# Hybrid trunk with pooling, stick-breaking attention, short convolution and adaptive RMSNorm

A Trainium2 kernel in Tile, and a series of changes to it. Each change is traced through the code, then its result is given.

The kernel keeps the activations transposed in eight `[P, S]` tiles `self.x` and runs two layers, each made of an adaptive norm, a projection, a mixer and an output projection. Weights stream in as units: `load_upto` starts a DMA into a `raw` tile, and `split_upto` divides it into a high part `whi` and a low part `wlo`, so that three matmuls in `mm3` stand for one fp32 product. PE and SP keep the order of the code under `manual_schedule`, and most ScalarE, VectorE and GpSimd work is scheduled freely, ordered by the tracked reads and writes of each tile. PSUM is shared between three `m` banks and five `z` banks. Each tag has a fixed number of slots, so the first write of a new tile waits for the readers of the tile whose slot it takes.

## The reference

~~~python
import jax, jax.numpy as jnp
from jax import lax
import numpy as np
D_MODEL = 1024
BATCH = 1
SEQ = 512
DEPTH = 2
EXPAND = 2
D_INNER = EXPAND * D_MODEL
D_POOL = D_INNER // 2
D_SB = D_INNER - D_POOL
POOL_WINDOWS = (2, 4, 8, 16)
N_POOL_GROUPS = len(POOL_WINDOWS)
POOL_GROUP = D_POOL // N_POOL_GROUPS
SB_HEAD_DIM = 64
SB_HEADS = D_SB // SB_HEAD_DIM
SB_BLOCK = 128
CONV_WIDTH = 3
D_CONV = D_INNER
D_IN_EVEN = D_POOL + 3 * D_SB + D_INNER
D_IN_ODD = 3 * D_CONV + D_INNER
N_EVEN = (DEPTH + 1) // 2
N_ODD = DEPTH // 2
EPS = 1e-6
kernel_name = "hybrid_pool_stickbreak_shortconv_adaln"
def rmsnorm(x, g):
    xf = x.astype(jnp.float32)
    y = xf * lax.rsqrt(jnp.mean(xf * xf, axis=-1, keepdims=True) + EPS)
    return (y * g.astype(jnp.float32)).astype(x.dtype)
def adaln_params(c, w, b):
    m = jax.nn.silu(c) @ w + b
    shift, scale, gate = jnp.split(m, 3, axis=-1)
    return shift[:, None, :], scale[:, None, :], gate[:, None, :]
def pool_mixer(u, w_grp, scale):
    bsz, s, _ = u.shape
    uf = u.astype(jnp.float32)
    cs = jnp.cumsum(uf, axis=1)
    pos = jnp.arange(s, dtype=jnp.float32)
    outs = []
    for gi, w in enumerate(POOL_WINDOWS):
        sl = slice(gi * POOL_GROUP, (gi + 1) * POOL_GROUP)
        cg = cs[..., sl]
        prev = jnp.pad(cg, ((0, 0), (w, 0), (0, 0)))[:, :s]
        count = jnp.minimum(pos + 1.0, float(w))[None, :, None]
        outs.append((cg - prev) / count - uf[..., sl])
    p = jnp.stack(outs, axis=2).astype(u.dtype)
    y = jnp.einsum('bsgc,gcd->bsgd', p, w_grp).reshape(bsz, s, D_POOL)
    return y * scale
def stick_breaking_attention(q, k, v):
    bsz, s, _, _ = q.shape
    qh, kh, vh = (jnp.swapaxes(t, 1, 2) for t in (q, k, v))
    inv_sqrt = 1.0 / np.sqrt(SB_HEAD_DIM).astype(np.float32)
    outs = []
    for blk in range(s // SB_BLOCK):
        q0 = blk * SB_BLOCK
        end = q0 + SB_BLOCK
        qb = qh[:, :, q0:end]
        kb = kh[:, :, :end]
        vb = vh[:, :, :end]
        z = jnp.einsum('bhqd,bhkd->bhqk', qb, kb).astype(jnp.float32) * inv_sqrt
        q_pos = jnp.arange(q0, end)[:, None]
        k_pos = jnp.arange(end)[None, :]
        causal = k_pos < q_pos
        log_fail = jnp.where(causal, -jax.nn.softplus(z), 0.0)
        after = lax.cumsum(log_fail, axis=3, reverse=True) - log_fail
        a = jnp.where(causal, jnp.exp(jax.nn.log_sigmoid(z) + after), 0.0)
        outs.append(jnp.einsum('bhqk,bhkd->bhqd', a.astype(vb.dtype), vb))
    o = jnp.concatenate(outs, axis=2)
    return jnp.swapaxes(o, 1, 2).reshape(bsz, s, SB_HEADS * SB_HEAD_DIM)
def even_mixer(h, w_in, pool_w, pool_scale, w_out):
    bsz, s, _ = h.shape
    proj = h @ w_in
    u_pool, q, k, v, gate = jnp.split(
        proj, [D_POOL, D_POOL + D_SB, D_POOL + 2 * D_SB, D_POOL + 3 * D_SB], axis=-1)
    y_pool = pool_mixer(u_pool, pool_w, pool_scale)
    shp = (bsz, s, SB_HEADS, SB_HEAD_DIM)
    y_sb = stick_breaking_attention(q.reshape(shp), k.reshape(shp), v.reshape(shp))
    y = jnp.concatenate([y_pool, y_sb], axis=-1) * jax.nn.silu(gate)
    return y @ w_out
def odd_mixer(h, w_in, conv_w, conv_b, w_out):
    s = h.shape[1]
    proj = h @ w_in
    gb, gc, u, gate = jnp.split(proj, [D_CONV, 2 * D_CONV, 3 * D_CONV], axis=-1)
    u = gc * u
    up = jnp.pad(u, ((0, 0), (CONV_WIDTH - 1, 0), (0, 0)))
    conv = conv_b + sum(up[:, j:j + s] * conv_w[j] for j in range(CONV_WIDTH))
    y = gb * conv * jax.nn.silu(gate)
    return y @ w_out
def setup_inputs(seed: int = 0) -> dict:
    key = jax.random.key(seed)
    ks = jax.random.split(key, 16)
    f32 = jnp.float32
    D = D_MODEL
    nrm = lambda k, shp, sc: jax.random.normal(k, shp, f32) * sc
    return {
        "x": nrm(ks[0], (BATCH, SEQ, D), 1.0),
        "c": nrm(ks[1], (BATCH, D), 1.0),
        "norm_g": 1.0 + nrm(ks[2], (DEPTH, D), 0.02),
        "ada_w": nrm(ks[3], (DEPTH, D, 3 * D), 0.1 * D ** -0.5),
        "ada_b": nrm(ks[4], (DEPTH, 3 * D), 0.01),
        "even_w_in": nrm(ks[5], (N_EVEN, D, D_IN_EVEN), D ** -0.5),
        "pool_w": nrm(ks[6], (N_EVEN, N_POOL_GROUPS, POOL_GROUP, POOL_GROUP), POOL_GROUP ** -0.5),
        "pool_scale": 1.0 + nrm(ks[7], (N_EVEN, D_POOL), 0.02),
        "even_w_out": nrm(ks[8], (N_EVEN, D_INNER, D), D_INNER ** -0.5),
        "odd_w_in": nrm(ks[9], (N_ODD, D, D_IN_ODD), D ** -0.5),
        "conv_w": nrm(ks[10], (N_ODD, CONV_WIDTH, D_CONV), CONV_WIDTH ** -0.5),
        "conv_b": nrm(ks[11], (N_ODD, D_CONV), 0.01),
        "odd_w_out": nrm(ks[12], (N_ODD, D_INNER, D), D_INNER ** -0.5),
        "final_g": 1.0 + nrm(ks[13], (D,), 0.02),
    }
def reference(x, c, norm_g, ada_w, ada_b, even_w_in, pool_w, pool_scale, even_w_out,
              odd_w_in, conv_w, conv_b, odd_w_out, final_g):
    for i in range(DEPTH):
        shift, scale, gate = adaln_params(c, ada_w[i], ada_b[i])
        h = rmsnorm(x, norm_g[i]) * (1.0 + scale) + shift
        j = i // 2
        if i % 2 == 0:
            y = even_mixer(h, even_w_in[j], pool_w[j], pool_scale[j], even_w_out[j])
        else:
            y = odd_mixer(h, odd_w_in[j], conv_w[j], conv_b[j], odd_w_out[j])
        x = x + ((1.0 + gate) * y).astype(x.dtype)
    return rmsnorm(x, final_g)
_drawn_inputs = setup_inputs
def setup_inputs(seed=0):
    import zlib
    import numpy as np
    out = dict(_drawn_inputs(seed))
    spreads = {}
    factors = {'ada_b': 2.971, 'pool_scale': 19.607, 'conv_b': 25.831, 'final_g': 7.533}
    for name, (base, spread) in spreads.items():
        noise = np.random.default_rng([zlib.crc32(name.encode()), seed]).standard_normal(out[name].shape)
        drawn = base * np.exp(spread * noise) if base else spread * noise
        out[name] = __import__('jax').numpy.asarray(drawn.astype(out[name].dtype))
    for name, factor in factors.items():
        out[name] = (out[name] * factor).astype(out[name].dtype)
    return out
~~~

## The kernel

This version passes the check below.

~~~python
from contextlib import ExitStack
import concourse.bass as bass
import concourse.tile as tile
from concourse import mybir
from concourse.masks import make_identity
F32 = mybir.dt.float32
F32R = mybir.dt.float32r
AF = mybir.ActivationFunctionType
ALU = mybir.AluOpType
PSUM = bass.MemoryType.PSUM
PE = mybir.EngineType.PE
ACT = mybir.EngineType.Activation
DVE = mybir.EngineType.DVE
POOL = mybir.EngineType.Pool
SP = mybir.EngineType.SP
P = 128
S = 512
D = 1024
KT = D // P
EPS = 1e-6
WINDOWS = (2, 4, 8, 16)
PAD = 16
C_G = 0
C_B = 16
C_PS = 64
C_CW = 72
C_CB = 120
C_FG = 136
C_INV = 144
N_CST = 160
class Trunk:
    def __init__(self, ctx, tc, io):
        self.tc, self.nc, self.io = tc, tc.nc, io
        pool = lambda name, bufs, **kw: ctx.enter_context(tc.tile_pool(name=name, bufs=bufs, **kw))
        self.c1 = pool("c1", 1)
        self.wp = pool("wp", 2)
        self.yp = pool("yp", 9)
        self.ap = pool("ap", 1)
        self.tp = pool("tp", 2)
        self.pm = pool("pm", 3, space=PSUM)
        self.pz = pool("pz", 5, space=PSUM)
        self.units = []
        self.loaded = 0
        self.split_done = 0
        self.used = 0
    def t512(self, tag, n=S, bufs=2):
        return self.tp.tile([P, n], F32, tag=tag, name=tag, bufs=bufs)
    def hilo(self, hi, lo, src, eng=None):
        self.nc.scalar.copy(out=hi, in_=src)
        (eng or self.nc.vector).tensor_tensor(out=lo, in0=src, in1=hi.bitcast(F32), op=ALU.subtract)
    def add_unit(self, src, cols=1024, lo_eng=None):
        self.units.append(dict(src=src, cols=cols, lo_eng=lo_eng, dst=None))
        return len(self.units) - 1
    def load_upto(self, n):
        while self.loaded < min(n, len(self.units)):
            u = self.units[self.loaded]
            u["raw"] = self.wp.tile([P, 1024], F32, tag="raw", name="raw", bufs=3)
            self.nc.sync.dma_start(u["raw"][:, : u["cols"]], u["src"])
            self.loaded += 1
    def split_upto(self, n):
        while self.split_done < min(n, len(self.units)):
            self.load_upto(self.split_done + 1)
            u = self.units[self.split_done]
            c = u["cols"]
            if u["dst"] is None:
                hi = self.wp.tile([P, 1024], F32R, tag="whi", name="whi", bufs=3)
                lo = self.wp.tile([P, 1024], F32R, tag="wlo", name="wlo", bufs=3)
            else:
                hi, lo = u["dst"]
            self.hilo(hi[:, :c], lo[:, :c], u["raw"][:, :c], u["lo_eng"])
            u["w"] = (hi, lo)
            self.split_done += 1
    def next_unit(self, ahead=2):
        i = self.used
        self.split_upto(i + 1)
        self.load_upto(i + 3)
        self.split_upto(i + 1 + ahead)
        self.load_upto(i + 4)
        self.used += 1
        return self.units[i]["w"]
    def ada_load(self, layer, part, kt, early=None):
        if early is not None:
            raw = early[:, (2 * kt + part) % 4]
        else:
            raw = self.wp.tile([P, 1024], F32, tag="araw", name="araw", bufs=3)
        self.nc.sync.dma_start(raw, self.io["ada"][layer, part * KT + kt])
        return raw
    def ada_dot(self, layer, part, kt, raw, ordered=False):
        nc = self.nc
        col = self.adacol(layer, part, kt)
        b = C_B + layer * 24 + part * KT + kt
        ins = nc.vector.tensor_tensor_reduce(
            raw, raw, self.cbc, 1.0, self.cst[:, b : b + 1], ALU.mult, ALU.add, col
        )
        if ordered:
            self.tc.keep_in_program_order(ins)
        if part == 1:
            nc.vector.scalar_tensor_tensor(
                col, col, 1.0, self.cst[:, C_G + layer * 8 + kt : C_G + layer * 8 + kt + 1], ALU.add, ALU.mult
            )
        elif part == 2:
            nc.vector.tensor_scalar_add(col, col, 1.0)
    def ada_next(self, n):
        for _ in range(min(n, len(self.ada_rest))):
            a = self.ada_rest.pop(0)
            self.ada_dot(*a, self.ada_load(*a), True)
    def adacol(self, layer, part, kt):
        i = layer * 24 + part * KT + kt
        return self.ada[:, i : i + 1]
    def square(self, kt, sl, out=None):
        sq = self.t512("t") if out is None else out
        n = sl.stop - sl.start
        self.nc.scalar.activation(sq[:, :n], self.x[kt][:, sl], AF.Square)
        return sq
    def colsum(self, ps, t, first, last):
        self.nc.tensor.matmul(ps, self.ones, t, start=first, stop=last)
    def rstd(self, ps, rs, sl):
        nc = self.nc
        n = sl.stop - sl.start
        y = rs[:, sl]
        nc.scalar.activation(y, ps, AF.Abs_reciprocal_sqrt, bias=self.eps, scale=1.0 / D)
        v = self.t512("sgp")[:, :n]
        r = self.t512("sgp")[:, :n]
        nc.scalar.activation(r, y, AF.Square)
        if n == S:
            nc.scalar.activation(v, ps, AF.Identity, bias=self.heps, scale=-0.5 / D)
        else:
            nc.vector.tensor_scalar(v, ps, -0.5 / D, -0.5 * EPS, ALU.mult, ALU.add)
        nc.vector.tensor_tensor(out=r, in0=r, in1=v, op=ALU.mult)
        nc.vector.scalar_tensor_tensor(y, r, 1.5, y, ALU.add, ALU.mult)
        return y
    def warm(self, n):
        ps = self.zbank()
        for _ in range(n):
            self.nc.tensor.matmul(ps, self.zero[:, :P], self.zero, start=True, stop=True)
    def preload_rsqrt(self, after):
        n = after.shape[0]
        self.nc.scalar.activation(self.junk[:n], after, AF.Abs_reciprocal_sqrt, bias=self.eps[:n], scale=0.0)
    def h_scale(self, layer, kt, rstd, sl):
        t = self.t512("t")[:, : sl.stop - sl.start]
        self.nc.vector.scalar_tensor_tensor(
            t, self.x[kt][:, sl], self.adacol(layer, 1, kt), rstd, ALU.mult, ALU.mult
        )
        return t
    def h_hi(self, layer, kt, t, sl):
        self.nc.scalar.activation(self.hh[kt][:, sl], t, AF.Identity, bias=self.adacol(layer, 0, kt))
    def h_lo(self, layer, kt, t, sl):
        self.nc.vector.scalar_tensor_tensor(
            self.hl[kt][:, sl], t, self.adacol(layer, 0, kt), self.hh[kt][:, sl].bitcast(F32), ALU.add, ALU.subtract
        )
    def make_h(self, layer, kt, rstd, sl):
        t = self.h_scale(layer, kt, rstd, sl)
        self.h_hi(layer, kt, t, sl)
        self.h_lo(layer, kt, t, sl)
    def mm3(self, ps, wh, wl, xh, xl, first, last):
        mm = self.nc.tensor.matmul
        mm(ps, wh, xh, start=first, stop=False)
        mm(ps, wh, xl, start=False, stop=False)
        mm(ps, wl, xh, start=False, stop=last)
    def mtile(self):
        wh, wl = self.next_unit()
        ps = self.pm.tile([P, S], F32, tag="m", name="m")
        for k in range(KT):
            c = slice(k * P, (k + 1) * P)
            self.mm3(ps, wh[:, c], wl[:, c], self.hh[k], self.hl[k], k == 0, k == KT - 1)
        return ps
    def ytile(self):
        return (
            self.yp.tile([P, S], F32R, tag="yh", name="yh"),
            self.yp.tile([P, S], F32R, tag="yl", name="yl"),
        )
    def silu_ps(self, ps, tag):
        sg = self.t512(tag)
        self.nc.scalar.activation(sg, ps, AF.Sigmoid)
        self.nc.vector.tensor_tensor(out=sg, in0=sg, in1=ps, op=ALU.mult)
        return sg
    def out_mm(self, ps, w, ys, ks, sl=slice(0, S), n=8):
        wh, wl = w
        for k in ks:
            c = slice(k * P, (k + 1) * P)
            yh, yl = ys[k]
            self.mm3(ps[:, sl], wh[:, c], wl[:, c], yh[:, sl], yl[:, sl], k == 0, k == n - 1)
    def x_add(self, layer, mt, ps, sl=slice(0, S)):
        x = self.x[mt][:, sl]
        self.nc.vector.scalar_tensor_tensor(x, ps[:, sl], self.adacol(layer, 2, mt), x, ALU.mult, ALU.add)
    def mbank(self):
        return self.pm.tile([P, S], F32, tag="m", name="m")
    def zbank(self):
        return self.pz.tile([P, S], F32, tag="z", name="zb")
    def outproj(self, layer, ys, hook=None):
        for mt in range(8):
            w = self.next_unit()
            ps = self.mbank()
            self.out_mm(ps, w, ys, range(8))
            self.x_add(layer, mt, ps)
            if hook:
                hook(mt)
    def outproj_norm(self, layer, ys, late=None):
        acc = []
        full, ha, hb = slice(0, S), slice(0, 256), slice(256, S)
        def post(mt, ps):
            self.x_add(layer, mt, ps)
            if mt == 0:
                acc.append(self.square(mt, full, self.t512("yt", bufs=1)))
            else:
                sq = self.square(mt, full)
                self.nc.vector.tensor_tensor(out=acc[0], in0=acc[0], in1=sq, op=ALU.add)
        first = 0
        if late:
            w0, w1 = self.next_unit(), self.next_unit(1)
            p0, p1 = self.mbank(), self.mbank()
            early = (0, 1, 4, 5, 6)
            self.out_mm(p0, w0, ys, early)
            late()
            self.out_mm(p1, w1, ys, early)
            for ks in ((2, 3), (7,)):
                self.out_mm(p0, w0, ys, ks)
                self.out_mm(p1, w1, ys, ks)
            post(0, p0)
            post(1, p1)
            first = 2
        for mt in range(first, 6):
            w = self.next_unit()
            ps = self.mbank()
            self.out_mm(ps, w, ys, range(8))
            post(mt, ps)
        w6, w7 = self.next_unit(), self.next_unit()
        p6, p7 = self.mbank(), self.mbank()
        self.out_mm(p6, w6, ys, range(8), ha)
        self.x_add(layer, 6, p6, ha)
        s6 = self.square(6, ha, self.t512("u0", S + PAD, 1))
        self.out_mm(p7, w7, ys, range(8), ha)
        self.x_add(layer, 7, p7, ha)
        s7 = self.square(7, ha, self.t512("u1", S + PAD, 1))
        sa = self.zbank()[:, :256]
        self.out_mm(p6, w6, ys, range(5), hb)
        self.colsum(sa, acc[0][:, ha], True, False)
        self.colsum(sa, s6[:, :256], False, False)
        self.colsum(sa, s7[:, :256], False, True)
        self.out_mm(p6, w6, ys, range(5, 8), hb)
        rs = self.t512("u", S + PAD, 1)
        ra = self.rstd(sa, rs, ha)
        self.x_add(layer, 6, p6, hb)
        s6b = self.square(6, hb, self.t512("u0", S + PAD, 1))
        self.out_mm(p7, w7, ys, range(8), hb)
        self.x_add(layer, 7, p7, hb)
        s7b = self.square(7, hb, self.t512("u1", S + PAD, 1))
        def second():
            sb = self.zbank()[:, :256]
            self.colsum(sb, acc[0][:, hb], True, False)
            self.colsum(sb, s6b[:, :256], False, False)
            self.colsum(sb, s7b[:, :256], False, True)
            return self.rstd(sb, rs, hb)
        return ra, second
    def qk_post(self, ps, which):
        nc = self.nc
        lo_half, hi_half = slice(0, 64), slice(64, 128)
        ap = self.ap
        if which == "q":
            qe = ap.tile([P, S], F32R, tag="qe", name="qe")
            qo = ap.tile([P, S], F32R, tag="qo", name="qo")
            nc.scalar.copy(out=qe[lo_half], in_=ps[lo_half])
            nc.scalar.copy(out=qo[hi_half], in_=ps[hi_half])
            nc.vector.tensor_tensor(out=qe[hi_half], in0=ps[lo_half], in1=qe[lo_half].bitcast(F32), op=ALU.subtract)
            nc.vector.tensor_tensor(out=qo[lo_half], in0=ps[hi_half], in1=qo[hi_half].bitcast(F32), op=ALU.subtract)
            self.q = (qe, qo)
        else:
            ks = []
            for own, oth, s in ((lo_half, hi_half, "e"), (hi_half, lo_half, "o")):
                kh = ap.tile([P, S], F32R, tag="kh" + s, name="kh" + s)
                kl = self.kl[s]
                nc.scalar.copy(out=kh[own], in_=ps[own])
                nc.scalar.copy(out=kh[oth], in_=ps[own])
                nc.vector.tensor_tensor(out=kl[own], in0=ps[own], in1=kh[own].bitcast(F32), op=ALU.subtract)
                ks.append((kh, kl))
            self.k = ks
    ZOFF = {3: 0, 2: 512, 0: 896, 1: 1024}
    TOFF = {0: 0, 1: 512, 3: 896, 2: 1024}
    def attn_z(self, par):
        nc = self.nc
        q = self.q[par]
        kh, kl = self.k[par]
        sw = self.ap.tile([P, 1280], F32, tag="s", name="s", bufs=2)
        fw = self.ap.tile([P, 1280], F32, tag="f", name="f", bufs=2)
        for blocks in ((3,), (2, 0), (1,)):
            ps = self.pz.tile([P, S], F32, tag="z", name="z")
            o0 = self.ZOFF[blocks[0]]
            for i in blocks:
                n = (i + 1) * P
                o = self.ZOFF[i] - o0
                qs = q[:, i * P : (i + 1) * P]
                nc.tensor.matmul(ps[:, o : o + n], qs, kh[:, :n], start=True, stop=False)
                nc.tensor.matmul(ps[:, o : o + n], qs, kl[:, :n], start=False, stop=True)
            w = sum((i + 1) * P for i in blocks)
            nc.scalar.activation(fw[:, o0 : o0 + w], ps[:, :w], AF.Sigmoid, scale=-0.125)
            nc.scalar.activation(sw[:, o0 : o0 + w], ps[:, :w], AF.Sigmoid, scale=0.125)
            for i in blocks:
                n = (i + 1) * P
                o = self.ZOFF[i]
                d = slice(o + i * P, o + n)
                nc.gpsimd.affine_select(
                    out=sw[:, d], in_=sw[:, d], pattern=[[-1, P]], compare_op=ALU.is_gt,
                    fill=0.0, base=0, channel_multiplier=1,
                )
                r = fw[:, o : o + n][:, ::-1]
                nc.vector.tensor_tensor_scan(r, r, self.mask[:, S - n :][:, ::-1], 1.0, ALU.mult, ALU.max)
        nc.vector.tensor_tensor(out=sw[:, :1279], in0=sw[:, :1279], in1=fw[:, 1:], op=ALU.mult)
        return sw
    def attn_t(self, sw):
        nc = self.nc
        ah = self.ap.tile([P, 1280], F32R, tag="ah", name="ah")
        al = self.ap.tile([P, 1280], F32R, tag="al", name="al")
        for cols in ((0,), (1, 3), (2,)):
            ps = self.pz.tile([P, S], F32, tag="z", name="z")
            o0 = self.TOFF[cols[0]]
            for kb in cols:
                for i in range(kb, 4):
                    so = self.ZOFF[i] + kb * P
                    do = self.TOFF[kb] + (i - kb) * P - o0
                    nc.tensor.transpose(ps[:, do : do + P], sw[:, so : so + P], self.ident)
            w = sum((4 - kb) * P for kb in cols)
            self.hilo(ah[:, o0 : o0 + w], al[:, o0 : o0 + w], ps[:, :w])
        return ah, al
    def attn_av(self, head, a):
        vs = self.vs
        ps = self.pm.tile([P, S], F32, tag="m", name="av")
        c = (head % 8) * P
        for n, t in enumerate(a):
            for kb in range(4):
                o = self.TOFF[kb]
                w = (4 - kb) * P
                self.nc.tensor.matmul(
                    ps[:, kb * P :], vs[:, kb, c : c + P], t[:, o : o + w],
                    start=(n == 0 and kb == 0), stop=(n == 1 and kb == 3),
                )
        return ps
    def av_post(self, par, ps, yt):
        nc = self.nc
        own = slice(0, 64) if par == 0 else slice(64, 128)
        oth = slice(64, 128) if par == 0 else slice(0, 64)
        nc.scalar.copy(out=yt[own], in_=ps[oth])
        nc.vector.tensor_tensor(out=yt[own], in0=ps[own], in1=yt[own], op=ALU.add)
    def v_post(self, ps, tb):
        nc = self.nc
        d = self.vs[:, tb].rearrange("p (g c) -> p g c", c=256)
        sp = ps.rearrange("p (g c) -> p g c", c=128)
        nc.scalar.copy(out=d[:, :, 0:64], in_=sp[:, :, 0:64])
        nc.scalar.copy(out=d[:, :, 192:256], in_=sp[:, :, 64:128])
        nc.vector.tensor_tensor(
            out=d[:, :, 64:128], in0=sp[:, :, 0:64], in1=d[:, :, 0:64].bitcast(F32), op=ALU.subtract
        )
        nc.vector.tensor_tensor(
            out=d[:, :, 128:192], in0=sp[:, :, 64:128], in1=d[:, :, 192:256].bitcast(F32), op=ALU.subtract
        )
    def pool_u(self, ps, j):
        nc = self.nc
        w = WINDOWS[j // 2]
        N = S + PAD
        u = self.t512("u", N, 1)
        nc.gpsimd.memset(u[:, :PAD], 0.0)
        nc.scalar.copy(out=u[:, PAD:], in_=ps)
        s, sh, n = u, 1, 0
        while sh < w:
            nx = self.t512("u%d" % (n % 2), N, 1)
            lo = 2 * sh - 1
            nc.vector.tensor_tensor(out=nx[:, lo:], in0=s[:, lo:], in1=s[:, lo - sh : N - sh], op=ALU.add)
            s, sh, n = nx, sh * 2, n + 1
        p = self.t512("t2")
        nc.vector.scalar_tensor_tensor(p, s[:, PAD:], 1.0 / w, u[:, PAD:], ALU.mult, ALU.subtract)
        inv = self.cst[:, C_INV : C_INV + w]
        nc.vector.tensor_tensor(out=s[:, PAD : PAD + w], in0=s[:, PAD : PAD + w], in1=inv, op=ALU.mult)
        nc.vector.tensor_tensor(out=p[:, :w], in0=s[:, PAD : PAD + w], in1=u[:, PAD : PAD + w], op=ALU.subtract)
        h, l = self.ytile()
        self.hilo(h, l, p)
        return h, l
    def pool_group(self, g, ps_in, sgs):
        nc = self.nc
        ys = []
        wh, wl = self.next_unit()
        for m in range(2):
            ps = self.zbank()
            for k in range(2):
                c = slice(k * 256 + m * P, k * 256 + (m + 1) * P)
                self.mm3(ps, wh[:, c], wl[:, c], ps_in[k][0], ps_in[k][1], k == 0, k == 1)
            t = self.t512("t")
            j = 2 * g + m
            nc.vector.scalar_tensor_tensor(
                t, ps, self.cst[:, C_PS + j : C_PS + j + 1], sgs[m], ALU.mult, ALU.mult
            )
            y = self.ytile()
            self.hilo(y[0], y[1], t)
            ys.append(y)
        return ys
    def run(self):
        nc, io, tc = self.nc, self.io, self.tc
        c1 = self.c1
        self.crow = self.wp.tile([P, 1024], F32, tag="araw", name="crow", bufs=3)[0:1]
        nc.sync.dma_start(self.crow, io["c"])
        self.x = [c1.tile([P, S], F32, name="x%d" % k) for k in range(KT)]
        for k in range(KT):
            nc.sync.dma_start(self.x[k], io["x"][k])
        self.ident = c1.tile([P, P], F32, name="ident")
        make_identity(nc, self.ident)
        self.ones = c1.tile([P, P], F32, name="ones")
        nc.vector.memset(self.ones, 1.0)
        self.zero = self.ap.tile([P, S], mybir.dt.bfloat16, tag="ah", name="zero")
        nc.gpsimd.memset(self.zero, 0.0)
        self.mask = c1.tile([P, S], mybir.dt.bfloat16, name="mask")
        nc.vector.memset(self.mask, 0.0)
        nc.gpsimd.affine_select(
            out=self.mask[:, S - P :], in_=self.mask[:, S - P :], pattern=[[-1, P]], compare_op=ALU.is_gt,
            fill=1.0, base=0, channel_multiplier=1,
        )
        small = c1.tile([P, 52], F32, name="small")
        self.ada, self.eps, self.heps, self.junk = small[:, :48], small[:, 48:49], small[:, 49:50], small[:, 50:51]
        nc.vector.memset(self.eps, EPS)
        nc.vector.memset(self.heps, -0.5 * EPS)
        self.cst = c1.tile([P, N_CST], F32, name="cst")
        self.cbc = c1.tile([P, D], F32, name="cbc")
        self.hh = [c1.tile([P, S], F32R, name="hh%d" % k) for k in range(KT)]
        self.hl = [c1.tile([P, S], F32R, name="hl%d" % k) for k in range(KT)]
        with tc.manual_schedule(engines={PE, SP}):
            self.layer0()
            self.layer1()
    POOLS = (6, 7, 4, 5, 2, 3, 0, 1)
    def plan_l0(self):
        io = self.io
        for k in range(KT):
            self.add_unit(io["w0s"][k], 896, self.nc.gpsimd)
        self.seq = []
        base = {"u": 0, "q": 8, "k": 16, "gp": 24, "ga": 32}
        def m(kind, j):
            self.seq.append((kind, j))
            self.add_unit(io["w0m"][base[kind] + j])
        def pg(g):
            self.seq.append(("pg", g))
            self.add_unit(io["pw"][g], 512)
        for p in range(8):
            if p:
                m("q", p), m("k", p)
                if p in (2, 4):
                    pg(self.POOLS[p - 1] // 2)
                m("ga", p)
            m("u", self.POOLS[p])
            if p == 7:
                pg(1)
            m("gp", self.POOLS[p])
            if p == 4:
                self.seq.append(("v", 1))
                for i in range(4):
                    self.add_unit(io["w0v"][i])
                self.seq.append(("out", 0))
                for mt in range(8):
                    self.add_unit(io["w0o"][mt, 0])
        pg(0)
        self.seq.append(("out", 1))
        for mt in range(8):
            self.add_unit(io["w0o"][mt, 1])
    def start(self):
        nc, io = self.nc, self.io
        full = slice(0, S)
        crow = self.crow
        sg = self.ap.tile([P, 1024], F32, tag="s", name="csg", bufs=2)[0:1]
        nc.scalar.activation(sg, crow, AF.Sigmoid)
        self.preload_rsqrt(sg[0:1, 0:1])
        nc.vector.tensor_tensor(out=crow, in0=crow, in1=sg, op=ALU.mult)
        self.warm(12)
        pc = [self.mbank() for _ in range(2)]
        for i in range(2):
            nc.tensor.matmul(pc[i], self.ones[0:1, :], crow[:, i * 512 : (i + 1) * 512], start=True, stop=True)
        ps = self.zbank()
        sqs = [self.ap.tile([P, 2, S], F32, tag="sf"[i % 2], name="sq", bufs=2) for i in range(4)]
        for k in range(KT):
            sq = self.square(k, full, sqs[k // 2][:, k % 2])
            if k in (0, 2, 4):
                acc = sq
            elif k < 7:
                (nc.gpsimd if k < 4 else nc.vector).tensor_tensor(out=acc, in0=acc, in1=sq, op=ALU.add)
            if k in (1, 3, 6, 7):
                self.colsum(ps, acc if k < 7 else sq, k == 1, k == 7)
        self.warm(14)
        for i in range(2):
            nc.scalar.copy(out=self.cbc[:, i * 512 : (i + 1) * 512], in_=pc[i])
        nc.sync.dma_start(self.cst, io["cst"])
        ring = self.ap.tile([P, 4, 1024], F32, tag="vs", name="ring")
        raws = {}
        def load(part, k):
            if k < KT:
                raws[part, k] = self.ada_load(0, part, k, ring)
        def dot(part, k):
            if k < KT:
                self.ada_dot(0, part, k, raws[part, k])
        load(1, 0), load(0, 0)
        self.load_upto(1)
        load(1, 1), load(0, 1)
        self.load_upto(2)
        dot(1, 0)
        dot(0, 0)
        rstd = self.rstd(ps, self.t512("u", S + PAD, 1), full)
        pv = [self.zbank() for _ in range(4)]
        pq = [self.zbank(), self.mbank(), self.mbank()]
        for k in range(KT):
            t = self.h_scale(0, k, rstd, full)
            if k:
                dot(0, k)
            self.split_upto(k + 1)
            self.h_hi(0, k, t, full)
            dot(1, k + 1)
            self.h_lo(0, k, t, full)
            load(1, k + 2), load(0, k + 2)
            self.load_upto(k + 3)
            wh, wl = self.next_unit(0)
            f, l = k == 0, k == KT - 1
            mm = nc.tensor.matmul
            tok = [slice(tb * P, (tb + 1) * P) for tb in range(4)]
            col = [slice(512 + i * P, 512 + (i + 1) * P) for i in range(3)]
            hh, hl = self.hh[k], self.hl[k]
            for n, (h, w) in enumerate(((hh, wh), (hl, wh), (hh, wl))):
                for ps, c in zip(pv, tok):
                    mm(ps, h[:, c], w[:, :512], start=f and n == 0, stop=l and n == 2)
                for ps, c in zip(pq, col):
                    mm(ps, w[:, c], h, start=f and n == 0, stop=l and n == 2)
        return pv, pq
    def layer0(self):
        nc, io = self.nc, self.io
        self.plan_l0()
        self.plan_l1()
        with self.tc.manual_schedule(engines={ACT, DVE, POOL}):
            pv, pq = self.start()
        self.vs = self.ap.tile([P, 4, 1024], F32R, tag="vs", name="vs")
        self.kl = {}
        for e, z in (("e", slice(64, P)), ("o", slice(0, 64))):
            self.kl[e] = self.ap.tile([P, S], F32R, tag="kl" + e, name="kl" + e)
            nc.vector.memset(self.kl[e][z].bitcast(F32), 0.0)
        self.qk_post(pq[0], "q")
        self.qk_post(pq[1], "k")
        for tb in range(2):
            self.v_post(pv[tb], tb)
        sga = {0: self.silu_ps(pq[2], "sga")}
        for tb in range(2, 4):
            self.v_post(pv[tb], tb)
        self.ada_rest = [(0, 2, k) for k in range(KT)] + [(1, pt, k) for pt in range(3) for k in range(KT)]
        ya, yp, pin, sgp = {}, {}, {}, {}
        st = {}
        def tr(p, par):
            st["a"] = self.attn_t(st.pop(("s", p, par)))
        def av(p, par):
            if par == 0:
                st["yt"] = self.t512("yt", bufs=1)
            aps = self.attn_av(2 * p + par, st["a"])
            self.av_post(par, aps, st["yt"])
            if par == 1:
                t = self.t512("t")
                nc.vector.tensor_tensor(out=t, in0=st["yt"], in1=sga.pop(p), op=ALU.mult)
                ya[p] = self.ytile()
                self.hilo(ya[p][0], ya[p][1], t)
        def z(p, par):
            st[("s", p, par)] = self.attn_z(par)
        p = 0
        for kind, j in self.seq:
            if kind == "q":
                p = j
                self.qk_post(self.mtile(), "q")
                tr(j - 1, 0)
            elif kind == "k":
                self.qk_post(self.mtile(), "k")
                av(j - 1, 0)
                tr(j - 1, 1)
            elif kind == "pg":
                yp[2 * j], yp[2 * j + 1] = self.pool_group(
                    j, (pin[2 * j], pin[2 * j + 1]), (sgp[2 * j], sgp[2 * j + 1])
                )
                if j == 1:
                    tr(7, 0)
            elif kind == "ga":
                sga[j] = self.silu_ps(self.mtile(), "sga")
                z(j, 0)
            elif kind == "u":
                pin[j] = self.pool_u(self.mtile(), j)
                if p == 0:
                    z(0, 0)
                else:
                    z(p, 1)
                    av(p - 1, 1)
            elif kind == "gp":
                sgp[j] = self.silu_ps(self.mtile(), "sgp")
                if p == 0:
                    z(0, 1)
                elif p == 7:
                    av(7, 0)
                    tr(7, 1)
            elif kind == "v":
                self.vs = self.ap.tile([P, 4, 1024], F32R, tag="vs", name="vs")
                pv = [self.zbank() for _ in range(4)]
                for i in range(4):
                    self.ada_next(2)
                    wh, wl = self.next_unit()
                    for kk in range(2):
                        k = 2 * i + kk
                        wc = slice(kk * 512, (kk + 1) * 512)
                        for tb in range(4):
                            c = slice(tb * P, (tb + 1) * P)
                            self.mm3v(
                                pv[tb], self.hh[k][:, c], self.hl[k][:, c], wh[:, wc], wl[:, wc], k == 0, k == KT - 1
                            )
                for tb in range(4):
                    self.v_post(pv[tb], tb)
            else:
                if j == 0:
                    ys = [yp[i] for i in self.POOLS[:4]] + [ya[i] for i in range(4)]
                    self.outproj(0, ys, lambda mt: self.ada_next(2))
                else:
                    def late():
                        av(7, 1)
                        ys[7] = ya[7]
                        self.preload_rsqrt(st["yt"][:, 0:1])
                        vs = self.ap.tile([P, 4, 1024], F32R, tag="vs", name="vw")
                        for i in range(2):
                            self.units[self.l1_first + i]["dst"] = (vs[:, 2 * i], vs[:, 2 * i + 1])
                        self.units[self.l1_first + 3]["dst"] = tuple(
                            self.ap.tile([P, 1024], F32R, tag=t, name="vw") for t in ("ah", "al")
                        )
                    ys = [yp[i] for i in self.POOLS[4:]] + [ya[4 + i] for i in range(3)] + [None]
                    self.ra, self.second = self.outproj_norm(0, ys, late)
    def mm3v(self, ps, hh, hl, wh, wl, first, last):
        mm = self.nc.tensor.matmul
        mm(ps, hh, wh, start=first, stop=False)
        mm(ps, hh, wl, start=False, stop=False)
        mm(ps, hl, wh, start=False, stop=last)
    def plan_l1(self):
        io = self.io
        self.l1_first = len(self.units)
        for g in range(2):
            for j in range(8 * g, 8 * g + 8):
                for part in (1, 2, 3, 0):
                    self.add_unit(io["w1m"][part * 16 + j])
            for mt in range(8):
                self.add_unit(io["w1o"][mt, g])
    def layer1(self):
        nc = self.nc
        ha, hb = slice(0, 256), slice(256, S)
        ra = self.ra
        ws = [self.next_unit() for _ in range(4)]
        pj = [self.mbank() for _ in range(2)] + [self.zbank() for _ in range(2)]
        for half, sl in enumerate((ha, hb)):
            for k in range(KT):
                self.make_h(1, k, ra, sl)
                c = slice(k * P, (k + 1) * P)
                for (wh, wl), ps in zip(ws, pj):
                    self.mm3(ps[:, sl], wh[:, c], wl[:, c], self.hh[k][:, sl], self.hl[k][:, sl], k == 0, k == KT - 1)
                if half == 0 and k == 2:
                    rb = self.second()
            ra = rb
        ys = []
        for j in range(16):
            get = (lambda: pj.pop(0)) if j == 0 else self.mtile
            pc = get()
            gc = self.t512("t")
            nc.scalar.copy(out=gc, in_=pc)
            pu = get()
            cu = self.t512("u", S + PAD, 1)
            nc.gpsimd.memset(cu[:, :PAD], 0.0)
            nc.vector.tensor_tensor(out=cu[:, PAD:], in0=pu, in1=gc, op=ALU.mult)
            acc = self.t512("t2")
            wc = lambda i: self.cst[:, C_CW + i * 16 + j : C_CW + i * 16 + j + 1]
            nc.vector.tensor_scalar(
                acc, cu[:, PAD:], wc(2), self.cst[:, C_CB + j : C_CB + j + 1], ALU.mult, ALU.add
            )
            for i in (1, 0):
                o = PAD - 2 + i
                nc.vector.scalar_tensor_tensor(acc, cu[:, o : o + S], wc(i), acc, ALU.mult, ALU.add)
            pg = get()
            sg = self.t512("sga")
            nc.scalar.activation(sg, pg, AF.Silu)
            pb = get()
            nc.vector.tensor_tensor(out=acc, in0=acc, in1=pb, op=ALU.mult)
            nc.vector.tensor_tensor(out=acc, in0=acc, in1=sg, op=ALU.mult)
            y = self.ytile()
            self.hilo(y[0], y[1], acc)
            ys.append(y)
            self.ada_next(1)
            if j == 7:
                self.outproj(1, ys)
                ys = []
        self.preload_rsqrt(sg[:, 0:1])
        ra, second = self.outproj_norm(1, ys)
        fg = lambda k: self.cst[:, C_FG + k : C_FG + k + 1]
        def scale(k, sl):
            x = self.x[k][:, sl]
            nc.scalar.activation(x, x, AF.Copy, scale=fg(k))
        for half, sl in enumerate((ha, hb)):
            gps = (2, 3, 4, 5, 6) if half == 0 else (3, 4, 5)
            tags = (("khe", "kho", "kle", "klo"), ("qe", "qo", "s", "f"))[half]
            o = [self.ap.tile([P, 2, 256], F32, tag=t, name="o", bufs=2 if t in "sf" else 1) for t in tags]
            for k in gps:
                scale(k, sl)
            if half:
                ra = second()
            for k in (0, 3, 1, 4, 2, 5, 6, 7):
                d, x = o[k // 2][:, k % 2], self.x[k][:, sl]
                if k in gps:
                    nc.gpsimd.tensor_tensor(out=d, in0=x, in1=ra, op=ALU.mult)
                else:
                    nc.vector.scalar_tensor_tensor(d, x, fg(k), ra, ALU.mult, ALU.mult)
            for q in range(4):
                (nc.scalar if half and q > 1 else nc.sync).dma_start(self.io["out"][half, q], o[q])
def _layout(inp):
    import numpy as np
    f = lambda n: np.asarray(inp[n])
    col = lambda a, n: a.reshape(n, P).T
    mt = lambda w, n: w.reshape(KT, P, n, P).transpose(2, 1, 0, 3).reshape(n, P, KT * P)
    a = {}
    a["x"] = f("x")[0].T.reshape(KT, P, S)
    a["c"] = f("c")
    a["ada"] = f("ada_w").transpose(0, 2, 1).reshape(2, 24, P, D)
    w0 = f("even_w_in")[0]
    v = w0[:, 3072:4096]
    sel = np.concatenate([w0[:, :3072], w0[:, 4096:]], axis=1)
    a["w0m"] = mt(sel, 40)
    a["w0s"] = np.concatenate(
        [v[:, :512], w0[:, 1024:1152], w0[:, 2048:2176], w0[:, 5120:5248]], axis=1
    ).reshape(KT, P, 896)
    a["w0v"] = v[:, 512:].reshape(4, 2, P, 512).transpose(0, 2, 1, 3).reshape(4, P, 1024)
    wo = lambda w: w.reshape(16, P, 8, P).transpose(2, 1, 0, 3)
    w0o = wo(f("even_w_out")[0])
    pools = list(Trunk.POOLS)
    order = pools[:4] + [8, 9, 10, 11] + pools[4:] + [12, 13, 14, 15]
    a["w0o"] = w0o[:, :, order].reshape(8, P, 2, 1024).transpose(0, 2, 1, 3)
    a["pw"] = f("pool_w")[0].reshape(4, 2, P, 256).transpose(0, 2, 1, 3).reshape(4, P, 512)
    a["w1m"] = mt(f("odd_w_in")[0], 64)
    a["w1o"] = wo(f("odd_w_out")[0]).reshape(8, P, 2, 1024).transpose(0, 2, 1, 3)
    inv = np.broadcast_to((1.0 / np.arange(1, 17)).astype(np.float32), (P, 16))
    a["cst"] = np.concatenate(
        [
            col(f("norm_g"), 16), col(f("ada_b"), 48), col(f("pool_scale"), 8), col(f("conv_w"), 48),
            col(f("conv_b"), 16), col(f("final_g"), 8), inv,
        ],
        axis=1,
    )
    return {k: np.ascontiguousarray(t) for k, t in a.items()}
def kernel(**inputs):
    import numpy as np
    import concourse.bacc as bacc
    from concourse.bass_utils import run_bass_kernel_spmd
    nc = bacc.Bacc("TRN2", target_bir_lowering=False, num_devices=1, dynamic_dma_scratch_size=1024)
    a = _layout(inputs)
    arrays = {"in_" + k: v for k, v in a.items()}
    io = {
        k: nc.dram_tensor("in_" + k, v.shape, mybir.dt.from_np(v.dtype), kind="ExternalInput").ap()
        for k, v in a.items()
    }
    io["out"] = nc.dram_tensor("out", (2, 4, P, 2, 256), F32, kind="ExternalOutput").ap()
    with tile.TileContext(nc) as tc:
        with ExitStack() as ctx:
            Trunk(ctx, tc, io).run()
    r = run_bass_kernel_spmd(nc, [arrays], core_ids=[0])
    o = np.asarray(r.results[0]["out"]).transpose(0, 4, 1, 3, 2)
    return np.ascontiguousarray(o).reshape(1, S, D)
~~~

## The check

Each version is built for the chip and then run in the instruction-level simulator with its race detector on. The run must end, and the outputs must be finite and agree with the reference within bounds. A version can fail by a data race (a PSUM bank conflict among them), a semaphore race, a deadlock, NaN or inf, wrong values, a read of memory that it has not written, or a refusal by the build. The simulator fills memory that was never written with NaN and refuses most reads of bytes that still belong to an earlier tile. Tile gives a tile its slot at its first write; tiles of one tag take their slots in the order in which the code first writes them, while other ready work may be reordered; a deadlock over slots is found when the kernel is built.

## Change 1, to the kernel above

~~~diff
--- before.py
+++ after.py
@@ -45,9 +45,12 @@
         self.used = 0
     def t512(self, tag, n=S, bufs=2):
         return self.tp.tile([P, n], F32, tag=tag, name=tag, bufs=bufs)
-    def hilo(self, hi, lo, src, eng=None):
-        self.nc.scalar.copy(out=hi, in_=src)
-        (eng or self.nc.vector).tensor_tensor(out=lo, in0=src, in1=hi.bitcast(F32), op=ALU.subtract)
+    def hilo(self, hi, lo, src, eng=None, ordered=False):
+        a = self.nc.scalar.copy(out=hi, in_=src)
+        b = (eng or self.nc.vector).tensor_tensor(out=lo, in0=src, in1=hi.bitcast(F32), op=ALU.subtract)
+        if ordered:
+            self.tc.keep_in_program_order(a)
+            self.tc.keep_in_program_order(b)
     def add_unit(self, src, cols=1024, lo_eng=None):
         self.units.append(dict(src=src, cols=cols, lo_eng=lo_eng, dst=None))
         return len(self.units) - 1
@@ -57,7 +60,7 @@
             u["raw"] = self.wp.tile([P, 1024], F32, tag="raw", name="raw", bufs=3)
             self.nc.sync.dma_start(u["raw"][:, : u["cols"]], u["src"])
             self.loaded += 1
-    def split_upto(self, n):
+    def split_upto(self, n, ordered=False):
         while self.split_done < min(n, len(self.units)):
             self.load_upto(self.split_done + 1)
             u = self.units[self.split_done]
@@ -67,7 +70,7 @@
                 lo = self.wp.tile([P, 1024], F32R, tag="wlo", name="wlo", bufs=3)
             else:
                 hi, lo = u["dst"]
-            self.hilo(hi[:, :c], lo[:, :c], u["raw"][:, :c], u["lo_eng"])
+            self.hilo(hi[:, :c], lo[:, :c], u["raw"][:, :c], u["lo_eng"], ordered)
             u["w"] = (hi, lo)
             self.split_done += 1
     def next_unit(self, ahead=2):
@@ -224,34 +227,33 @@
             ps = self.mbank()
             self.out_mm(ps, w, ys, range(8))
             post(mt, ps)
-        w6, w7 = self.next_unit(), self.next_unit()
+        w6, w7 = self.next_unit(), self.next_unit(4)
         p6, p7 = self.mbank(), self.mbank()
+        rs = self.t512("u", S + PAD, 1)
+        acc = acc[0]
+        def post6(sl):
+            self.x_add(layer, 6, p6, sl)
+            sq = self.square(6, sl, self.t512("u0", S + PAD, 1))[:, :256]
+            self.nc.vector.tensor_tensor(out=acc[:, sl], in0=acc[:, sl], in1=sq, op=ALU.add)
+        def post7(sl):
+            self.x_add(layer, 7, p7, sl)
+            return self.square(7, sl, self.t512("u1", S + PAD, 1))[:, :256]
+        def stats(sl, sq):
+            ps = self.zbank()[:, :256]
+            self.colsum(ps, acc[:, sl], True, False)
+            self.colsum(ps, sq, False, True)
+            return self.rstd(ps, rs, sl)
         self.out_mm(p6, w6, ys, range(8), ha)
-        self.x_add(layer, 6, p6, ha)
-        s6 = self.square(6, ha, self.t512("u0", S + PAD, 1))
+        post6(ha)
         self.out_mm(p7, w7, ys, range(8), ha)
-        self.x_add(layer, 7, p7, ha)
-        s7 = self.square(7, ha, self.t512("u1", S + PAD, 1))
-        sa = self.zbank()[:, :256]
+        sq = post7(ha)
         self.out_mm(p6, w6, ys, range(5), hb)
-        self.colsum(sa, acc[0][:, ha], True, False)
-        self.colsum(sa, s6[:, :256], False, False)
-        self.colsum(sa, s7[:, :256], False, True)
+        ra = stats(ha, sq)
         self.out_mm(p6, w6, ys, range(5, 8), hb)
-        rs = self.t512("u", S + PAD, 1)
-        ra = self.rstd(sa, rs, ha)
-        self.x_add(layer, 6, p6, hb)
-        s6b = self.square(6, hb, self.t512("u0", S + PAD, 1))
+        post6(hb)
         self.out_mm(p7, w7, ys, range(8), hb)
-        self.x_add(layer, 7, p7, hb)
-        s7b = self.square(7, hb, self.t512("u1", S + PAD, 1))
-        def second():
-            sb = self.zbank()[:, :256]
-            self.colsum(sb, acc[0][:, hb], True, False)
-            self.colsum(sb, s6b[:, :256], False, False)
-            self.colsum(sb, s7b[:, :256], False, True)
-            return self.rstd(sb, rs, hb)
-        return ra, second
+        sq = post7(hb)
+        return ra, lambda: stats(hb, sq)
     def qk_post(self, ps, which):
         nc = self.nc
         lo_half, hi_half = slice(0, 64), slice(64, 128)
@@ -474,11 +476,11 @@
             sq = self.square(k, full, sqs[k // 2][:, k % 2])
             if k in (0, 2, 4):
                 acc = sq
-            elif k < 7:
+            else:
                 (nc.gpsimd if k < 4 else nc.vector).tensor_tensor(out=acc, in0=acc, in1=sq, op=ALU.add)
-            if k in (1, 3, 6, 7):
-                self.colsum(ps, acc if k < 7 else sq, k == 1, k == 7)
-        self.warm(14)
+            if k in (1, 3, 7):
+                self.colsum(ps, acc, k == 1, k == 7)
+        self.warm(22)
         for i in range(2):
             nc.scalar.copy(out=self.cbc[:, i * 512 : (i + 1) * 512], in_=pc[i])
         nc.sync.dma_start(self.cst, io["cst"])
@@ -640,7 +642,7 @@
         nc = self.nc
         ha, hb = slice(0, 256), slice(256, S)
         ra = self.ra
-        ws = [self.next_unit() for _ in range(4)]
+        ws = [self.next_unit(0) for _ in range(4)]
         pj = [self.mbank() for _ in range(2)] + [self.zbank() for _ in range(2)]
         for half, sl in enumerate((ha, hb)):
             for k in range(KT):
@@ -650,6 +652,8 @@
                     self.mm3(ps[:, sl], wh[:, c], wl[:, c], self.hh[k][:, sl], self.hl[k][:, sl], k == 0, k == KT - 1)
                 if half == 0 and k == 2:
                     rb = self.second()
+                if half == 1 and k < 4 and k % 2:
+                    self.split_upto(self.used + k // 2 + 1, True)
             ra = rb
         ys = []
         for j in range(16):
~~~

The change folds the tile-6 square into `acc`, shares one `stats` helper between both halves, drops one `colsum` from `start`, and moves layer-1 weight splits, pinning two with `keep_in_program_order`. Two things are to be checked: whether the pinned splits get their `whi` and `wlo` slots without waiting on later work, and whether `acc[:, sl]` holds tiles 0 to 6 whenever `stats` reads it.

Let L be `l1_first`. The `w7` call is `next_unit(4)` at i = L-1, so it splits through unit L+3. The four `next_unit(0)` calls split nothing more, and the last runs `load_upto` to L+7. `self.used` is then L+4, so k = 1 splits unit L+4 and k = 3 splits L+5.

Units L, L+1 and L+3 got a `dst` in `late`, so the three `whi` and `wlo` slots pass through L-2, L-1, L+2, L+4, L+5. L+4 takes the slot of `w6` and L+5 that of `w7`; their readers are the `p6` and `p7` matmuls, issued on PE before `layer1`. Raw slots come from L+1 and L+2, already split. Every wait points to earlier code, so pinning closes no circle.

`acc` starts as the square of tile 0, and `post` adds tiles 1 to 5 at full width. `post6(sl)` adds tile 6 before `stats(sl, sq)` in both halves, and `colsum` reads that same tracked tile. Tile 7 enters through `sq`. In `start`, the three sums cover squares 0-1, 2-3 and 4-7.

Verdict: it passes the check.

Result: the version passed the check.

## Change 2, on top of change 1

~~~diff
--- before.py
+++ after.py
@@ -45,12 +45,9 @@
         self.used = 0
     def t512(self, tag, n=S, bufs=2):
         return self.tp.tile([P, n], F32, tag=tag, name=tag, bufs=bufs)
-    def hilo(self, hi, lo, src, eng=None, ordered=False):
-        a = self.nc.scalar.copy(out=hi, in_=src)
-        b = (eng or self.nc.vector).tensor_tensor(out=lo, in0=src, in1=hi.bitcast(F32), op=ALU.subtract)
-        if ordered:
-            self.tc.keep_in_program_order(a)
-            self.tc.keep_in_program_order(b)
+    def hilo(self, hi, lo, src, eng=None):
+        self.nc.scalar.copy(out=hi, in_=src)
+        (eng or self.nc.vector).tensor_tensor(out=lo, in0=src, in1=hi.bitcast(F32), op=ALU.subtract)
     def add_unit(self, src, cols=1024, lo_eng=None):
         self.units.append(dict(src=src, cols=cols, lo_eng=lo_eng, dst=None))
         return len(self.units) - 1
@@ -60,7 +57,7 @@
             u["raw"] = self.wp.tile([P, 1024], F32, tag="raw", name="raw", bufs=3)
             self.nc.sync.dma_start(u["raw"][:, : u["cols"]], u["src"])
             self.loaded += 1
-    def split_upto(self, n, ordered=False):
+    def split_upto(self, n):
         while self.split_done < min(n, len(self.units)):
             self.load_upto(self.split_done + 1)
             u = self.units[self.split_done]
@@ -70,7 +67,7 @@
                 lo = self.wp.tile([P, 1024], F32R, tag="wlo", name="wlo", bufs=3)
             else:
                 hi, lo = u["dst"]
-            self.hilo(hi[:, :c], lo[:, :c], u["raw"][:, :c], u["lo_eng"], ordered)
+            self.hilo(hi[:, :c], lo[:, :c], u["raw"][:, :c], u["lo_eng"])
             u["w"] = (hi, lo)
             self.split_done += 1
     def next_unit(self, ahead=2):
@@ -653,7 +650,7 @@
                 if half == 0 and k == 2:
                     rb = self.second()
                 if half == 1 and k < 4 and k % 2:
-                    self.split_upto(self.used + k // 2 + 1, True)
+                    self.split_upto(self.used + k // 2 + 1)
             ra = rb
         ys = []
         for j in range(16):
~~~

The change removes the `ordered` option from `hilo` and `split_upto`, so the two weight splits in the second half of `layer1` are no longer passed to `keep_in_program_order`. Two things are to be checked: whether those splits still finish before `mtile` reads their `whi` and `wlo`, and whether any order the scheduler picks for them leaves every slot wait satisfiable.

With L as `l1_first`, the two splits write units L+4 and L+5, and `u["w"]` stores the tiles. At j = 1, `mtile` calls `next_unit`, which returns those same tiles, and `mm3` reads their slices. The ScalarE copy writes `hi`, the subtract reads `hi` and writes `lo`, and the matmuls read both. These are tracked read-after-write edges on the tiles, so the matmuls wait for the splits wherever the scheduler places them.

First writes of one tag keep code order. The three `whi` and `wlo` slots go to L-2, L-1, L+2, L+4, L+5, since `dst` serves L, L+1 and L+3. L+4 needs the release of `w6`, and L+5 that of `w7`. Each release depends on the `p6` or `p7` matmuls, which read `ys` and their own weights, and the last of which follow the `colsum` of `ha` on PE.

None of that work reads L+4 or L+5. Their `raw` slots come from L+1 and L+2, split in the `w7` call. All edges run one way, so every order that respects them can finish.

Verdict: it passes the check.

Result: the version passed the check.

## Change 3, to the kernel above

~~~diff
--- before.py
+++ after.py
@@ -114,10 +114,10 @@
         return sq
     def colsum(self, ps, t, first, last):
         self.nc.tensor.matmul(ps, self.ones, t, start=first, stop=last)
-    def rstd(self, ps, rs, sl):
+    def rstd(self, ps, sl):
         nc = self.nc
         n = sl.stop - sl.start
-        y = rs[:, sl]
+        y = self.rs[:, sl]
         nc.scalar.activation(y, ps, AF.Abs_reciprocal_sqrt, bias=self.eps, scale=1.0 / D)
         v = self.t512("sgp")[:, :n]
         r = self.t512("sgp")[:, :n]
@@ -238,8 +238,7 @@
         self.colsum(sa, s6[:, :256], False, False)
         self.colsum(sa, s7[:, :256], False, True)
         self.out_mm(p6, w6, ys, range(5, 8), hb)
-        rs = self.t512("u", S + PAD, 1)
-        ra = self.rstd(sa, rs, ha)
+        ra = self.rstd(sa, ha)
         self.x_add(layer, 6, p6, hb)
         s6b = self.square(6, hb, self.t512("u0", S + PAD, 1))
         self.out_mm(p7, w7, ys, range(8), hb)
@@ -250,7 +249,7 @@
             self.colsum(sb, acc[0][:, hb], True, False)
             self.colsum(sb, s6b[:, :256], False, False)
             self.colsum(sb, s7b[:, :256], False, True)
-            return self.rstd(sb, rs, hb)
+            return self.rstd(sb, hb)
         return ra, second
     def qk_post(self, ps, which):
         nc = self.nc
@@ -415,6 +414,7 @@
         self.ada, self.eps, self.heps, self.junk = small[:, :48], small[:, 48:49], small[:, 49:50], small[:, 50:51]
         nc.vector.memset(self.eps, EPS)
         nc.vector.memset(self.heps, -0.5 * EPS)
+        self.rs = c1.tile([P, S], F32, name="rs")
         self.cst = c1.tile([P, N_CST], F32, name="cst")
         self.cbc = c1.tile([P, D], F32, name="cbc")
         self.hh = [c1.tile([P, S], F32R, name="hh%d" % k) for k in range(KT)]
@@ -496,7 +496,7 @@
         self.load_upto(2)
         dot(1, 0)
         dot(0, 0)
-        rstd = self.rstd(ps, self.t512("u", S + PAD, 1), full)
+        rstd = self.rstd(ps, full)
         pv = [self.zbank() for _ in range(4)]
         pq = [self.zbank(), self.mbank(), self.mbank()]
         for k in range(KT):
~~~

The change replaces the `rs` tile taken from tag `u` with one persistent `[P, S]` tile `self.rs` in pool `c1`, used by every `rstd` call. Two things are to be checked: whether all pools still fit in an SBUF partition with `self.rs` added, and whether each write to `self.rs` follows the last read of the values it replaces.

Bytes per partition in `c1`: 24 tiles `x`, `hh`, `hl` of 2,048, `cbc` 4,096, `mask` 1,024, `cst` 640, `ident` and `ones` 512 each, `small` 208, and now `self.rs` 2,048, together 58,192. `wp` has four tags of three 4,096-byte slots, 49,152. `yp` has two tags of nine 2,048-byte slots, 36,864. `ap` holds four `s` and `f` slots and `ah`, `al` of 5,120, `vs` of 16,384 and six q and k tiles of 2,048, 59,392. These four pools take 203,600.

`tp` needs 16,384 for `t`, `sgp`, `t2`, `sga`, 2,048 for `yt` and 6,336 for `u`, `u0`, `u1`: 24,768. Tag `u` stays, because `pool_u` and `layer1` use it. The Trainium skill's page "SBUF — State Buffer" gives 229,376 active bytes, and `dynamic_dma_scratch_size=1024` leaves 228,352. At most 24,752 remain for `tp`, 16 too few before any padding.

The order of writes to `self.rs` is sound: it is one tracked tile, and `ha` and `hb` are disjoint. The build still stops at pool `tp`.

Verdict: the build refuses it.

Result: the version was refused by the build.

~~~text
ValueError: Not enough space for pool "tp" with 24.1875 kb per partition, max_allocated=0 in MemoryType.SB. There was 24 kb per partition left
  Pool allocated at kernel.py:34
  line 754, in kernel: with ExitStack() as ctx:
~~~

## Change 4, on top of change 2

~~~diff
--- before.py
+++ after.py
@@ -224,7 +224,7 @@
             ps = self.mbank()
             self.out_mm(ps, w, ys, range(8))
             post(mt, ps)
-        w6, w7 = self.next_unit(), self.next_unit(4)
+        w6, w7 = self.next_unit(), self.next_unit()
         p6, p7 = self.mbank(), self.mbank()
         rs = self.t512("u", S + PAD, 1)
         acc = acc[0]
@@ -477,7 +477,7 @@
                 (nc.gpsimd if k < 4 else nc.vector).tensor_tensor(out=acc, in0=acc, in1=sq, op=ALU.add)
             if k in (1, 3, 7):
                 self.colsum(ps, acc, k == 1, k == 7)
-        self.warm(22)
+        self.warm(14)
         for i in range(2):
             nc.scalar.copy(out=self.cbc[:, i * 512 : (i + 1) * 512], in_=pc[i])
         nc.sync.dma_start(self.cst, io["cst"])
@@ -639,7 +639,7 @@
         nc = self.nc
         ha, hb = slice(0, 256), slice(256, S)
         ra = self.ra
-        ws = [self.next_unit(0) for _ in range(4)]
+        ws = [self.next_unit() for _ in range(4)]
         pj = [self.mbank() for _ in range(2)] + [self.zbank() for _ in range(2)]
         for half, sl in enumerate((ha, hb)):
             for k in range(KT):
@@ -649,8 +649,6 @@
                     self.mm3(ps[:, sl], wh[:, c], wl[:, c], self.hh[k][:, sl], self.hl[k][:, sl], k == 0, k == KT - 1)
                 if half == 0 and k == 2:
                     rb = self.second()
-                if half == 1 and k < 4 and k % 2:
-                    self.split_upto(self.used + k // 2 + 1)
             ra = rb
         ys = []
         for j in range(16):
~~~

The change restores the default lookahead of `next_unit` for `w7` and the four `ws`, removes the explicit `split_upto` calls from `layer1`, and shortens one `warm` call to 14. Two things are to be checked: whether units split ahead take `whi` and `wlo` slots whose readers come earlier in PE order, and whether each layer-1 unit with a `dst` has it set before its split.

Let L be `l1_first`. `next_unit()` at unit i splits through i+2. `w6` (i = L-2) therefore reaches L, `w7` reaches L+1, and the four `ws` calls reach L+2, L+3, L+4 and L+5. `dst` serves L, L+1 and L+3, so the three `whi` and `wlo` slots go to L-3, L-2, L-1, L+2, L+4, L+5.

L+2 takes the slot of the mt = 5 unit, L+4 that of `w6`, and L+5 that of `w7`. Their matmuls in `outproj_norm` are all issued on PE before `layer1`. The first `mtile` splits L+6 into the slot of L+2, whose readers are in the loop over both halves just above. Later, unit n takes the slot of n-3, read one `mtile` or `out_mm` earlier.

`late` runs after the calls for L-8 and L-7. Both reach `split_upto(L - 5)`, so the last unit split by then is L-6. `late` sets `dst` on L, L+1 and L+3, and L is first split in the `w6` call, after it. `warm(14)` only issues fewer matmuls into a bank that nothing reads.

Verdict: it passes the check.

Result: the version passed the check.

## Change 5, to the kernel above

~~~diff
--- before.py
+++ after.py
@@ -114,10 +114,10 @@
         return sq
     def colsum(self, ps, t, first, last):
         self.nc.tensor.matmul(ps, self.ones, t, start=first, stop=last)
-    def rstd(self, ps, rs, sl):
+    def rstd(self, ps, sl):
         nc = self.nc
         n = sl.stop - sl.start
-        y = rs[:, sl]
+        y = self.rs[:, sl]
         nc.scalar.activation(y, ps, AF.Abs_reciprocal_sqrt, bias=self.eps, scale=1.0 / D)
         v = self.t512("sgp")[:, :n]
         r = self.t512("sgp")[:, :n]
@@ -238,8 +238,7 @@
         self.colsum(sa, s6[:, :256], False, False)
         self.colsum(sa, s7[:, :256], False, True)
         self.out_mm(p6, w6, ys, range(5, 8), hb)
-        rs = self.t512("u", S + PAD, 1)
-        ra = self.rstd(sa, rs, ha)
+        ra = self.rstd(sa, ha)
         self.x_add(layer, 6, p6, hb)
         s6b = self.square(6, hb, self.t512("u0", S + PAD, 1))
         self.out_mm(p7, w7, ys, range(8), hb)
@@ -250,7 +249,7 @@
             self.colsum(sb, acc[0][:, hb], True, False)
             self.colsum(sb, s6b[:, :256], False, False)
             self.colsum(sb, s7b[:, :256], False, True)
-            return self.rstd(sb, rs, hb)
+            return self.rstd(sb, hb)
         return ra, second
     def qk_post(self, ps, which):
         nc = self.nc
@@ -281,7 +280,8 @@
         q = self.q[par]
         kh, kl = self.k[par]
         sw = self.ap.tile([P, 1280], F32, tag="s", name="s", bufs=2)
-        fw = self.ap.tile([P, 1280], F32, tag="f", name="f", bufs=2)
+        fw = self.ap.tile([P, 1281], F32, tag="f", name="f", bufs=2)
+        nc.gpsimd.memset(fw[:, 1280:1281], 1.0)
         for blocks in ((3,), (2, 0), (1,)):
             ps = self.pz.tile([P, S], F32, tag="z", name="z")
             o0 = self.ZOFF[blocks[0]]
@@ -304,7 +304,7 @@
                 )
                 r = fw[:, o : o + n][:, ::-1]
                 nc.vector.tensor_tensor_scan(r, r, self.mask[:, S - n :][:, ::-1], 1.0, ALU.mult, ALU.max)
-        nc.vector.tensor_tensor(out=sw[:, :1279], in0=sw[:, :1279], in1=fw[:, 1:], op=ALU.mult)
+        nc.vector.tensor_tensor(out=sw, in0=sw, in1=fw[:, 1:1281], op=ALU.mult)
         return sw
     def attn_t(self, sw):
         nc = self.nc
@@ -405,18 +405,21 @@
         nc.vector.memset(self.ones, 1.0)
         self.zero = self.ap.tile([P, S], mybir.dt.bfloat16, tag="ah", name="zero")
         nc.gpsimd.memset(self.zero, 0.0)
-        self.mask = c1.tile([P, S], mybir.dt.bfloat16, name="mask")
+        self.mask = c1.tile([P, S], F32, name="mask")
         nc.vector.memset(self.mask, 0.0)
         nc.gpsimd.affine_select(
             out=self.mask[:, S - P :], in_=self.mask[:, S - P :], pattern=[[-1, P]], compare_op=ALU.is_gt,
             fill=1.0, base=0, channel_multiplier=1,
         )
-        small = c1.tile([P, 52], F32, name="small")
-        self.ada, self.eps, self.heps, self.junk = small[:, :48], small[:, 48:49], small[:, 49:50], small[:, 50:51]
+        self.eps = c1.tile([P, 1], F32, name="eps")
         nc.vector.memset(self.eps, EPS)
+        self.heps = c1.tile([P, 1], F32, name="heps")
         nc.vector.memset(self.heps, -0.5 * EPS)
+        self.rs = c1.tile([P, S], F32, name="rs")
+        self.junk = c1.tile([P, 1], F32, name="junk")
         self.cst = c1.tile([P, N_CST], F32, name="cst")
         self.cbc = c1.tile([P, D], F32, name="cbc")
+        self.ada = c1.tile([P, 48], F32, name="ada_cols")
         self.hh = [c1.tile([P, S], F32R, name="hh%d" % k) for k in range(KT)]
         self.hl = [c1.tile([P, S], F32R, name="hl%d" % k) for k in range(KT)]
         with tc.manual_schedule(engines={PE, SP}):
@@ -496,7 +499,7 @@
         self.load_upto(2)
         dot(1, 0)
         dot(0, 0)
-        rstd = self.rstd(ps, self.t512("u", S + PAD, 1), full)
+        rstd = self.rstd(ps, full)
         pv = [self.zbank() for _ in range(4)]
         pq = [self.zbank(), self.mbank(), self.mbank()]
         for k in range(KT):
@@ -730,10 +733,11 @@
     a["w1m"] = mt(f("odd_w_in")[0], 64)
     a["w1o"] = wo(f("odd_w_out")[0]).reshape(8, P, 2, 1024).transpose(0, 2, 1, 3)
     inv = np.broadcast_to((1.0 / np.arange(1, 17)).astype(np.float32), (P, 16))
+    pad = np.zeros((P, N_CST - C_INV - 16), np.float32)
     a["cst"] = np.concatenate(
         [
             col(f("norm_g"), 16), col(f("ada_b"), 48), col(f("pool_scale"), 8), col(f("conv_w"), 48),
-            col(f("conv_b"), 16), col(f("final_g"), 8), inv,
+            col(f("conv_b"), 16), col(f("final_g"), 8), inv, pad,
         ],
         axis=1,
     )
~~~

The change gives `rstd` a persistent `self.rs`, makes `mask` F32, separates the `small` columns into tiles, and widens `fw` by a column of ones so the product covers all of `sw`. Two things are to be checked: whether `fw[:, 1:1281]` supplies the right written factor for every column of `sw`, and whether the enlarged tiles of all pools fit in an SBUF partition.

The `ZOFF` blocks fill columns 0 to 1279. The reversed scan leaves in `fw` at column k the product of failures from k to the block's end, with `self.mask` forcing 1 where a key is not causal; F32 holds the same 0 and 1. Column k of `sw` needs column k+1 of `fw`. At a block's last column `affine_select` has put 0 in every row, and its neighbour is a written value: the next block's first column, or column 1280, which `memset` set to 1.0. The product is right everywhere.

Bytes per partition in `c1`: 24 tiles of 2,048, `cbc` 4,096, `mask` and `self.rs` 2,048 each, `cst` 640, `ident` and `ones` 1,024, `ada` 192, three single columns 12, together 59,212. `wp` takes 49,152, `yp` 36,864, and `ap` 59,400 with two `f` slots of 5,124.

These sum to 204,628. `tp`, the last SBUF pool, needs 24,768, for 229,396 in all. The Trainium skill's page "SBUF — State Buffer" gives 229,376 active bytes, and `dynamic_dma_scratch_size=1024` leaves 228,352. `tp` lacks 1,044 bytes before any padding, so the build refuses it.

Verdict: the build refuses it.

Result: the version was refused by the build.

~~~text
ValueError: Not enough space for pool "tp" with 24.1875 kb per partition, max_allocated=0 in MemoryType.SB. There was 22.875 kb per partition left
  Pool allocated at kernel.py:34
  line 758, in kernel: with ExitStack() as ctx:
~~~
